# A change to a kernel

A Trainium2 kernel in raw Bass. Each change is traced through the code before it is run; then its result is given, and at the end why.

## The inputs

From the reference program:

~~~python
D_MODEL = 2048
BATCH = 1
SEQ = 256
DEPTH = 1
MEM_LEN = 256
CHUNK = 64
EPS = 1e-6
GLA_HEADS = 4
GLA_DK = D_MODEL // 16
GLA_DV = D_MODEL // 8
GLA_QK = GLA_HEADS * GLA_DK
GLA_V = GLA_HEADS * GLA_DV
GLA_RANK = 16
GLA_TAU = 16.0
GDN_HEADS = 8
GDN_DK = D_MODEL // 16
GDN_DV = D_MODEL // 16
GDN_QK = GDN_HEADS * GDN_DK
GDN_V = GDN_HEADS * GDN_DV
CONV_W = 4
XA_HEADS = 4
XA_DH = D_MODEL // 8
XA_W = XA_HEADS * XA_DH
N_BRANCH = 3
D_FF = ((8 * D_MODEL // 3 + 255) // 256) * 256
IN_SIZES = (GLA_QK, GLA_QK, GLA_V, GLA_RANK, GLA_V,
            2 * GDN_QK + GDN_V, GDN_HEADS, GDN_HEADS, GDN_V,
            XA_W, N_BRANCH * D_MODEL)
W_IN_COLS = sum(IN_SIZES)
kernel_name = "hybrid_gla_gdn_memxattn_macaron"
_drawn_inputs = setup_inputs
def setup_inputs(seed: int = 0) -> dict:
    key = jax.random.key(seed)
    ks = iter(list(jax.random.split(key, 40)))
    L = DEPTH
    def dense(shape, fan_in):
        return jax.random.normal(next(ks), shape, jnp.float32) * (fan_in ** -0.5)
    def gain(n):
        return 1.0 + 0.02 * jax.random.normal(next(ks), (L, n), jnp.float32)
    x = jax.random.normal(next(ks), (BATCH, SEQ, D_MODEL), jnp.float32)
    mem = jax.random.normal(next(ks), (BATCH, MEM_LEN, D_MODEL), jnp.float32)
    dt = jnp.exp(jax.random.uniform(next(ks), (L, GDN_HEADS), jnp.float32,
                                    jnp.log(1e-3), jnp.log(1e-1)))
    gdn_dt_bias = dt + jnp.log(-jnp.expm1(-dt))
    gdn_a_log = jnp.log(jax.random.uniform(next(ks), (L, GDN_HEADS), jnp.float32, 1.0, 16.0))
    return {
        "x": x,
        "mem": mem,
        "n_ffn1_pre": gain(D_MODEL),
        "w_ffn1_gu": dense((L, D_MODEL, 2 * D_FF), D_MODEL),
        "w_ffn1_down": dense((L, D_FF, D_MODEL), D_FF),
        "n_ffn1_post": gain(D_MODEL),
        "n_mix_pre": gain(D_MODEL),
        "w_in": dense((L, D_MODEL, W_IN_COLS), D_MODEL),
        "gla_w_lr2": dense((L, GLA_RANK, GLA_QK), GLA_RANK),
        "gla_b_lr": 0.1 * jax.random.normal(next(ks), (L, GLA_QK), jnp.float32),
        "gla_norm": gain(GLA_DV),
        "gdn_conv": dense((L, CONV_W, 2 * GDN_QK + GDN_V), CONV_W),
        "gdn_a_log": gdn_a_log,
        "gdn_dt_bias": gdn_dt_bias,
        "gdn_norm": gain(GDN_DV),
        "mem_norm": gain(D_MODEL),
        "w_mem_kv": dense((L, D_MODEL, 2 * XA_W), D_MODEL),
        "w_up_gla": dense((L, GLA_V, D_MODEL), GLA_V),
        "w_up_gdn": dense((L, GDN_V, D_MODEL), GDN_V),
        "w_up_xa": dense((L, XA_W, D_MODEL), XA_W),
        "w_out": dense((L, D_MODEL, D_MODEL), D_MODEL),
        "n_mix_post": gain(D_MODEL),
        "n_ffn2_pre": gain(D_MODEL),
        "w_ffn2_gu": dense((L, D_MODEL, 2 * D_FF), D_MODEL),
        "w_ffn2_down": dense((L, D_FF, D_MODEL), D_FF),
        "n_ffn2_post": gain(D_MODEL),
    }
def setup_inputs(seed=0):
    import zlib
    import numpy as np
    out = dict(_drawn_inputs(seed))
    spreads = {}
    factors = {'n_ffn1_pre': 2.868,
     'n_ffn1_post': 4.085,
     'gla_norm': 132.684,
     'gdn_norm': 132.445,
     'mem_norm': 29.717,
     'n_mix_post': 3.944,
     'n_ffn2_pre': 18.825,
     'n_ffn2_post': 93.76,
     'gla_b_lr': 2.807}
    for name, (base, spread) in spreads.items():
        noise = np.random.default_rng([zlib.crc32(name.encode()), seed]).standard_normal(out[name].shape)
        drawn = base * np.exp(spread * noise) if base else spread * noise
        out[name] = __import__('jax').numpy.asarray(drawn.astype(out[name].dtype))
    for name, factor in factors.items():
        out[name] = (out[name] * factor).astype(out[name].dtype)
    return out
~~~

## The kernel

This version passes the check below. Parts that the changes do not touch are left out, as marked.

~~~python
import math
import concourse.bass as bass
from concourse import mybir
from contextlib import ExitStack
D = 2048
SEQ = 256
P = 128
NT = SEQ // P
D_FF = ((8 * D // 3 + 255) // 256) * 256
CW = 512
UK = 2
RING = 4
RAW = 2 * RING
LOOK = RING
EPS = 1e-6
GLA_H, GLA_DK, GLA_DV = 4, D // 16, D // 8
# ... lines 17 to 19 left out
GLA_QK, GLA_V, RANK = GLA_H * GLA_DK, GLA_H * GLA_DV, 16
# ... lines 21 to 38 left out
KT_F = D_FF // P
KT_O = GLA_V // P
U_D, U_F, U_O = KT_D // UK, KT_F // UK, KT_O // UK
# ... lines 42 to 48 left out
UB, QB = {}, {}
# ... lines 50 to 66 left out
T_X, T_U, T_M3, T_H2 = 0, 4, 8, 9
R_X, R_MEM, R_D1, R_H1, R_OUT, R_H2, R_D2 = range(7)
LOADED = 48
NORMS = [(R_X, None), (R_MEM, None), (R_D1, None), (R_H1, None), (R_OUT, 0), (R_OUT, 1), (R_H2, None), (R_D2, 0), (R_D2, 1)]
# ... lines 71 to 77 stand in the diff
        "pe_once": ("small_done", "small_rows", "lrT_done", "gsum_done"),
        "dve_once": ("wsm_lo", "beta", "a_bias", "softplus_sum", "logdecay", "g_hi", "g_lo", "g_out", "g_rest", "neg_beta", "eye")}
ACT_GROUP = ("qexp_ready", "dec_ready", "xq_ready", "sq_ready", "sq_hi", "rn_log", "rn_ready", "xa_exp",
             "kb_ready", "probT_ready", "xa_hi", "gqk_ready", "lsl_ready", "bias_c", "gxe_ready", "wT_ready", "attx_ready",
             "state_ready", "gsq_ready", "osq_ready", "gln", "oln", "grn_ready", "orn_ready")
LOG_SCALE = -0.5 * math.log(GDN_D)
def hybrid_layer(nc, a, out, h_dram, mk_dram, mv_dram):
# ... lines 85 to 91 left out
    with ExitStack() as ctx:
        def sb(name, shape, dt=fp32):
            return ctx.enter_context(nc.sbuf_tensor(name, shape, dt))
        def overlay(*groups):
            made = {}
            most, size = 0, {fp32: 4, f32r: 4, mybir.dt.bfloat16: 2}
            for group in groups:
                total = 0
                with ExitStack() as c:
                    for name, shape, dt in group:
                        made[name] = c.enter_context(nc.sbuf_tensor(name, shape, dt))
                        n = size[dt]
                        for s in shape[1:]:
                            n *= s
                        total += -(-n // 32) * 32
                most = max(most, total)
            sb("held_" + groups[0][0][0], [P, most // 4])
            return made
        sems = {}
        def sem(name):
            if name not in sems:
                sems[name] = ctx.enter_context(nc.semaphore(name))
            return sems[name]
# ... lines 115 to 122 left out
        whi = sb("whi", [P, RING, UK, CW], f32r)
        ov = overlay([("raw", [P, RAW, UK, CW], fp32)], [("wlo", [P, RAW, UK, CW], f32r)])
        raw, wlo = ov["raw"], ov["wlo"]
        ov = overlay(
            [("act_hi", [P, KT_F, SEQ], f32r), ("act_lo", [P, KT_F, SEQ], f32r)],
            [("u_hi", [P, KT_D, SEQ], f32r), ("u_lo", [P, KT_D, SEQ], f32r),
             ("o_hi", [P, 3, KT_O, SEQ], f32r), ("o_lo", [P, 3, KT_O, SEQ], f32r),
             ("msum", [P, NT, CW], fp32), ("mtmp", [P, NT, CW], fp32)],
            [("below", [P, 2 * KT_D, SEQ], fp32), ("mkn", [P, NT, CW], fp32), ("mvn", [P, NT, CW], fp32),
             ("mkT", [P, 4, SEQ], fp32), ("wsm", [P, KT_D, 32], fp32), ("wsm2", [P, KT_D, 64], f32r),
             ("small_T", [64, SEQ], fp32)],
# ... lines 134 to 141 stand in the diff
        mkn, mvn, mkT, wsm, wsm2 = (ov[k] for k in ("mkn", "mvn", "mkT", "wsm", "wsm2"))
        wsmh, wsml = wsm2[:, :, 0:32], wsm2[:, :, 32:64]
        small_T, vec, convn, post_a = ov["small_T"], ov["vec"], ov["convn"], ov["post_a"]
        res_mix, post_mix = ov["res_mix"], ov["post_mix"]
        U4 = [P, 4, P]
        ov = overlay(
# ... lines 148 to 158 left out
            [("res_ffn2", [P, NT, D], fp32), ("post_ffn2", [P, D], fp32)])
        zbh, zbl, sqh, sql = (ov[k] for k in ("zbh", "zbl", "sqh", "sql"))
        x_hi, x_lo = ov["x_hi"], ov["x_lo"]
        m_turned, m_swapped = ov["m_turned"][:, :], ov["m_swapped"][:, :]
        block_res, block_post = (None, res_mix, ov["res_ffn2"]), (None, post_mix, ov["post_ffn2"])
        sq, decT, dec, zb, kbn, kend, qe = (ov[k] for k in ("sq", "decT", "dec", "zb", "kbn", "kend", "qe"))
        zg, gqk, cb, xqT, ge, gq = (ov[k] for k in ("zg", "gqk", "cb", "xqT", "ge", "gq"))
        att, rg, mkh, mvh = (ov[k] for k in ("att", "rg", "mkh", "mvh"))
        attx = cb[:, 0, :]
        pairs, att0, att1 = att[:, 0, :, :], att[:, 1, 0, :], att[:, 1, 1, :]
        own = xqT[:, 0, :].rearrange("p (t n) -> p t n", n=P)
        ov = overlay(
            [("nat", [P, NT, D], fp32), ("res", [P, 2, NT, CW], fp32)],
            [("pr", [P, 4, NT, CW], fp32), ("yr", [P, 10, SEQ], fp32)],
# ... lines 173 to 185 stand in the diff
            return v[:, 2 * SEVEN_AT[0]:2 * SEVEN_AT[0] + N7 * step, :].rearrange("p (s k) n -> p s k n", k=step)[:, :, 0:UK, :]
        def gate_t(t):
            return nat[:, t, 0:CW]
        def up_t(t):
            return nat[:, t, CW:2 * CW]
# ... lines 191 to 223 left out
        blk = sb("blk", [P, 6, P], mybir.dt.bfloat16)
# ... lines 225 to 240 left out
        rsw = sb("rsw", [P, 7, NT])
        rs = sb("rs", [P, 7, NT])
        bias_c = sb("bias_c", [P, 1])
        mx = sb("mx", [P, 4, NT])
# ... lines 245 to 252 stand in the diff
            return mix[:, b, :].rearrange("p (u n) -> p u n", n=P)
        def m2(b):
            return mix[:, b, :].rearrange("p (u n) -> p u n", n=SEQ)
        def units(w):
            return w.rearrange("(u k p) n -> u p k n", k=UK, p=P)
# ... lines 258 to 266 left out
        hi_ready, lo_ready, unit_used = sem("hi_ready"), sem("lo_ready"), sem("unit_used")
        raw_full = [sem(f"raw_full{s}") for s in range(RAW)]
# ... lines 269 to 272 left out
        def at(base, i, per, j):
            return base + i * per + j
        def per_chunk(f, i, per, j):
            return at((f * (N_GU - 1) - 1) * per, i, per, j)
        def sevens(f, i, s, per, j):
            return at((f * (N_GU - 1) - 1) * N7 * per, i, N7 * per, s * per + j)
# ... lines 279 to 285 left out
        def swap_act(n):
            nc.gpsimd.wait_ge(sem("act_turned"), n + 1)
            nc.gpsimd.wait_ge(sem("act_lo"), n + 1)
            swap_quarters(swapped, turned, sem("act_swapped"))
# ... lines 290 to 305 left out
        def _(sp):
            def load(n, j, pieces):
                s = j % RAW
                if not isinstance(n, int) or n >= RAW:
                    sp.wait_ge(unit_used, n - RAW + 1)
                col, left = 0, LOADED
                for src in pieces:
# ... lines 313 to 315 left out
                    sp.dma_start(raw[:, s, :, col:col + w], src).then_inc(raw_full[s], inc)
# ... lines 317 to 404 left out
        def _(pl):
# ... lines 406 to 452 left out
            def rsqrt(k, half=False, t=None):
# ... lines 454 to 457 left out
                pl.tensor_scalar(rsw[:, k, ts], ssum[:, k, ts], f / D, f * EPS, ALU.mult, ALU.add).then_inc(sem("norm_mean"), 1)
# ... lines 459 to 470 left out
            def fetch_block(b, post):
                pl.dma_start(block_post[b][:, :], post.broadcast_to([P, D])).then_inc(sem("post_in"), 16)
# ... lines 473 to 506 left out
            pl.dma_start(wsm[:, :, 0:RANK], w_all[:, :, IN_LR:IN_LR + RANK]).then_inc(sem("small_in"), 16)
            pl.dma_start(wsm[:, :, RANK:32], w_all[:, :, IN_B:IN_B + 2 * GDN_H]).then_inc(sem("small_in"), 16)
# ... lines 509 to 525 left out
            for g in range(NG):
# ... lines 527 to 542 left out
                pl.tensor_tensor(zg4, zg4, dnorm[:, :].unsqueeze(1).broadcast_to([P, 4, P]), ALU.mult).then_inc(sem("zg_ready"), 1)
# ... lines 544 to 559 left out
                for i in range(BLOCK - 1):
# ... lines 561 to 564 left out
                    pl.tensor_tensor(xcol[:, :, i + 1:], xcol[:, :, i + 1:], term[:, :, i + 1:], ALU.subtract).then_inc(sem("substituted"), 1)
# ... lines 566 to 583 left out
        def _(pe):
            def unit(n, j, hi, lo, k0, par, first, last, before):
                s, l = j % RING, j % RAW
                pe.wait_ge(lo_ready, n + 1)
# ... lines 588 to 602 left out
            def front(f, q):
                n0, tq = UB[f"gu{f + 1}"], (T_X, T_H2)[f]
                if f == 1:
                    pe.wait_ge(acc_out[0], q)
                for t in range(NT):
                    for j in range(SKEW):
                        if t == 0:
                            pe.wait_ge(lo_ready, n0 + j + 1)
# ... lines 611 to 623 left out
            def back(n0, j0, count, hi, lo, par, after=None):
                for t in range(NT):
                    for j in range(count - SKEW, count):
                        if t == 0:
                            pe.wait_ge(lo_ready, n0 + j + 1)
# ... lines 629 to 648 left out
            def gu(f, i, first):
# ... lines 650 to 661 left out
                for half in range(2):
                    chunk(at(base, i, 2 * U_D, half * U_D), half * U_D, U_D, x_hi, x_lo, half, q + i, between,
# ... lines 664 to 668 left out
            def quads(f, i):
                base, qa = UB[f"gu{f + 1}"], QB[f"gu{f + 1}"] // 2
                freed = {(0, 0): (sem("gate_row"), at(f * N_GU, i, 1, 0)), (0, 1): (acc_out[0], qa + i),
                         (1, 0): (sem("up_row"), at(f * N_GU, i, 1, 0)), (1, 1): (acc_out[1], qa + i)}
                def eight(q):
                    for c in range(2):
                        j = 2 * q + c
                        pe.wait_ge(lo_ready, at(base, i, 2 * U_D, j) + 1)
                        for t in range(NT):
                            if q == 0:
                                pe.wait_ge(*freed[c, t])
                            for k in range(UK):
                                rows, cols = UK * q + k, slice(t * P, (t + 1) * P)
                                ins = products(acc[:, c, t, :], (x_hi[:, rows, cols], x_lo[:, rows, cols]),
                                               (whi[:, j % RING, k, :], wlo[:, j % RAW, k, :]),
                                               q == 0 and k == 0, q == QUADS - 1 and k == UK - 1)
                            if q == QUADS - 1 and t == 0:
                                ins.then_inc(sem("row_done"), 1)
                        ins.then_inc(unit_used, 1)
                def seven(q, s):
# ... lines 689 to 695 stand in the diff
                        pe.wait_ge(sem("side_lo"), f + 1)
                        if f == 0:
                            pe.wait_ge(sem("vecT_ready"), 3)
                    pe.wait_ge(lo_ready, at(base, i, 2 * U_D, g) + 1)
                    products(mix[:, 0, :], x(0, TOP), w(g, 0), first, last)
                    products(acc[:, 0, 0, :], x(1, TOP), w(g, 1), False, False).then_inc(unit_used, 1)
                    pe.wait_ge(lo_ready, at(base, i, 2 * U_D, u) + 1)
                    products(mix[:, 3, :], extra(1), w(u, 0), first, last)
                    products(acc[:, 1, 0, :], extra(2), w(u, 1), False, False).then_inc(unit_used, 1)
                    pe.wait_ge(sem("sum_lo"), sevens(f, i, s, 1, 1))
                    products(mix[:, 1, :], x(0, BOTTOM), total(0), first, last)
                    products(mix[:, 2, :], extra(0), total(1), first, last)
                    products(acc[:, 0, 1, :], x(1, BOTTOM), total(2), False, False).then_inc(sem("sum_used"), 1)
                for q in range(QUADS):
                    if q in SEVEN_AT:
                        seven(q, SEVEN_AT.index(q))
# ... lines 712 to 786 left out
            def mixer_steps(slot, g):
# ... lines 788 to 791 left out
                need = lambda name, n=None: pe.wait_ge(*(in_group(name, g) if n is None else (sem(name), n)))
# ... lines 793 to 857 left out
                for i, l in enumerate(LEVELS):
                    if j == 6 + 2 * l:
                        need("xt_ready", g * 3 + i + 1)
                        need("lleft_ready", g * 3 + i + 1)
                        for h in range(2):
                            two = slice(2 * h, 2 * h + 2)
# ... lines 864 to 882 left out
                if j == 10:
                    need("gqk_ready")
                    nc.tensor.matmul(mix[:, 3, 0:SEQ], lr2g[:, :], lrT[:, :], start=True, stop=True).then_inc(sem("gla_lr"), 1)
# ... lines 886 to 991 left out
        def _(ac):
            act = nc.scalar.activation
            def split(n, per_i, j):
                i, n0, per = per_i
                if isinstance(n, int):
                    l, loads = (n + LOOK) % RAW, (n + LOOK) // RAW + 1
                else:
                    l, loads = (n0 + j + LOOK) % RAW, i * (per // RAW) + ((n0 + j + LOOK) // RAW + 1)
                ac.wait_ge(raw_full[l], loads * LOADED)
                ac.wait_ge(unit_used, n + 1)
                act(whi[:, l % RING], raw[:, l], ACT.Copy).then_inc(hi_ready, 1)
# ... lines 1003 to 1007 left out
            def squares(k, c, src):
                for t in range(NT):
# ... lines 1010 to 1012 left out
                    act(junk[:, :], src[:, t, :], ACT.Square, accum_out=ssp[:, k, t, c:c + 1]).then_inc(sem("squared"), 1)
            def square_rows(n, b, t):
# ... lines 1015 to 1020 left out
                act(junk[:, :], acc[:, 1, t, :], ACT.Square, accum_out=ssp[:, k, t, 3:4]).then_inc(sem("squared"), 1)
            def square_product(n, par, b, c):
                k = (None, R_OUT, R_D2)[b]
                ac.wait_ge(unit_used, n + 1)
                for t in range(NT):
# ... lines 1026 to 1028 left out
                    act(junk[:, :], acc[:, par, t, :], ACT.Square, accum_out=ssp[:, k, t, c:c + 1]).then_inc(sem("squared"), 1)
# ... lines 1030 to 1040 left out
            def upper(tq, dst, pair, gain=None, scale=1.0):
                v = mix[:, 2 * pair:2 * pair + 2, :].rearrange("p b (k s) -> p (b k) s", s=SEQ)
                ac.wait_ge(t_done, tq + 1)
                if gain is None:
                    act(dst, v, ACT.Copy, scale=scale).then_inc(t_hi, 2)
# ... lines 1046 to 1052 left out
            def upper_act(n, dst):
                ac.wait_ge(sem("act_swapped"), 256 * n + 256)
                act(blocks(dst), swapped.rearrange("p (q b l) -> p b q l", q=4, l=32), ACT.Copy).then_inc(sem("act_hi"), 1)
# ... lines 1056 to 1059 left out
            def take_out(n, par, dst, k):
                ac.wait_ge(unit_used, n + 1)
                for t in range(NT):
                    ins = act(dst[:, t, :], acc[:, par, t, :], ACT.Copy, scale=rs[:, k, t:t + 1])
                ins.then_inc(acc_out[par], 1)
            def gu(f, i, first):
                n0, q = UB[f"gu{f + 1}"], QB[f"gu{f + 1}"] // 2
                def tasks(j):
# ... lines 1068 to 1072 left out
                    if first and f == 0 and j == U_D:
                        ac.wait_ge(sem("vecT_done"), 2)
                        act(vecT[:, KT_D:], mix[:, 3, KT_D:4 * KT_D + 4], ACT.Copy).then_inc(sem("vecT_ready"), 1)
                        act(convT[:, :, :, :].rearrange("p a b c -> p (a b c)"), mix[:, 3, P:P + TAPS * 24],
                            ACT.Copy).then_inc(sem("vecT_ready"), 1)
                        ac.wait_ge(sem("vecT_ready"), 3)
                    if j == U_D - 1:
                        ac.wait_ge(sem("norm_rs"), norm_at((R_X, R_H2)[f]))
                        ac.wait_ge(t_lo, half_tiles((T_X, T_H2)[f] + 4))
                        if f == 1:
                            ac.wait_ge(sem("h_stored"), 8 * 16)
                        ac.wait_ge(unit_used, at(n0, i, 2 * U_D, j) + 1)
                        for t in range(NT):
                            act(gate_t(t), acc[:, 0, t, :], ACT.Silu,
                                scale=rs[:, (R_X, R_H2)[f], t:t + 1]).then_inc((sem("gate_row"), acc_out[0])[t], 1)
                    if j == 13:
# ... lines 1089 to 1095 stand in the diff
                def silu(t):
                    act(gate_t(t), gate_t(t), ACT.Silu, scale=rs[:, (R_X, R_H2)[f], t:t + 1]).then_inc(sem("gated"), 1)
                for j in range(2 * U_D):
                    s = SEVEN_AT.index((j + LOOK) // 2) if (j + LOOK) // 2 in SEVEN_AT else None
                    if s is not None and j % 2:
                        ac.wait_ge(sem("sums"), sevens(f, i, s, 4, 3))
                    split(at(n0, i, 2 * U_D, j), (i, n0, 2 * U_D), j)
                    if s is not None and j % 2:
                        ac.wait_ge(sem("sums"), sevens(f, i, s, 4, 4))
                        act(wsum_hi[:, :, :], wsum[:, :, :], ACT.Copy).then_inc(sem("sum_hi"), 1)
                    if j == UPPER_AT:
                        upper_act(f * N_GU - 1 + i, act_hi[:, ds(i * 4 - 4, 4), :])
                    if j == 2 * SEVEN_AT[-1]:
                        ac.wait_ge(unit_used, at(n0, i, 2 * U_D, j) + 1)
                        ac.wait_ge(sem("product"), at(f * N_GU, i, 1, 0))
                        act(gate_t(0), mix[:, 0, :], ACT.Copy).then_inc(sem("first_copied"), 1)
                    if j == 2 * U_D - 2:
                        ac.wait_ge(sem("gate_row"), at(f * N_GU, i, 1, 1))
                        silu(0)
                        ac.wait_ge(acc_out[0], at(q, i, 1, 1))
# ... lines 1116 to 1118 left out
            def down(f):
                n0, q = UB[f"down{f + 1}"], QB[f"down{f + 1}"] // 2
                def tasks(j):
# ... lines 1122 to 1127 left out
                    if f == 0 and j + 2 * U_F * i - MEM_TIME in MEM_AT:
                        c = MEM_AT.index(j + 2 * U_F * i - MEM_TIME)
                        ac.wait_ge(*rows_swapped(R_MEMORY + c))
                        upper_turned(x_hi[:, 4 * c:4 * c + 4, :], swapped, 2 * KT_D + 4 * c, sem("rows_hi"))
# ... lines 1132 to 1147 left out
            def memory():
                def tasks(j):
# ... lines 1150 to 1156 left out
                    if j == SPLIT_SMALL:
                        ac.wait_ge(sem("small_in"), 6 * 16)
                        act(wsmh, wsm[:, :, :], ACT.Copy).then_inc(once("wsm_hi")[0], 1)
# ... lines 1160 to 1174 left out
            def small_steps(j):
                if j == 0:
                    ac.wait_ge(*once("small_done"))
                    act(small_T[:, :], mix[0:64, 0, 0:SEQ], ACT.Copy).then_inc(once("small_T_ready")[0], 1)
                if j == 2:
# ... lines 1180 to 1185 left out
                    act(stw[:, 0], small[:, :, RANK:RANK + GDN_H], ACT.Tanh, scale=0.5).then_inc(once("tanh_b")[0], 1)
                if j == 3:
                    ac.wait_ge(*once("lrT_done"))
                    act(lrT[:, :], mix[0:RANK, 1, 0:SEQ], ACT.Copy).then_inc(once("lrT_ready")[0], 1)
# ... lines 1190 to 1199 left out
            def mixer_steps(slot, g):
# ... lines 1201 to 1203 left out
                need = lambda name, n=None: ac.wait_ge(*(in_group(name, g) if n is None else (sem(name), n)))
# ... lines 1205 to 1217 left out
                if j == 2:
# ... lines 1219 to 1222 left out
                    act(xqT[:, :, :], m2(3), ACT.Copy).then_inc(in_group("xq_ready")[0], 1)
                    need("conv_done", g * 3 + 1)
                    act(conv[:, 0:2, :], conv[:, 0:2, :], ACT.Silu).then_inc(sem("conv_silu"), 1)
                if j == 3:
# ... lines 1227 to 1233 left out
                    act(sqh[:, :, :], sq[:, :, :], ACT.Copy).then_inc(in_group("sq_hi")[0], 1)
# ... lines 1235 to 1247 left out
                if j == 6:
# ... lines 1249 to 1254 left out
                    act(probT[:, :, :], m2(3), ACT.Copy).then_inc(in_group("probT_ready")[0], 1)
                if j == 7:
                    need("xa_o")
                    act(o_hi[:, 2, ds(g * 2, 2), :], m2(3), ACT.Copy).then_inc(in_group("xa_hi")[0], 1)
                if j == 9:
                    need("gla_in")
                    act(gqk[:, 0, :], m2(3)[:, 0, :], ACT.Copy, scale=GLA_DK ** -0.5)
                    act(gqk[:, 1, :], m2(3)[:, 1, :], ACT.Copy).then_inc(in_group("gqk_ready")[0], 1)
# ... lines 1263 to 1269 left out
                for i, l in enumerate(LEVELS):
                    if j == 6 + 2 * l:
                        need("ux_done", g * 3 + i + 1)
                        act(tinv, m4(2)[:, 0:2, :], ACT.Copy).then_inc(sem("tinv_ready"), 1)
                for n in range(4):
                    if j == 11 + 2 * n:
                        lo = 1 if n == 0 else 0
                        need("gd_ready", g * 4 + n + 1)
                        act(ge[:, lo:2, :], ge[:, lo:2, :], ACT.Abs).then_inc(sem("gabs"), 1)
                        need("gabs", g * 4 + n + 1)
                        act(ge[:, lo:2, :], ge[:, lo:2, :], ACT.Exp, scale=-1.0 / GLA_TAU).then_inc(sem("gexp"), 1)
                if j == 19:
                    need("gla_s", g * 4 + 4)
                    act(bias_c[:, :], cb[:, 0, P - 1:P], ACT.Copy, scale=1.0 / GLA_TAU).then_inc(in_group("bias_c")[0], 1)
# ... lines 1284 to 1286 left out
                if j == 20:
                    need("gdn_uw")
                    act(wTn, m4(2)[:, 0:2, :], ACT.Copy).then_inc(in_group("wT_ready")[0], 1)
                if j == 21:
                    need("gla_x")
                    act(attx, mix[:, 3, 0:P], ACT.Copy).then_inc(in_group("attx_ready")[0], 1)
                    need("gdn_s")
                    act(state, m4(1)[:, 0:2, :], ACT.Copy).then_inc(in_group("state_ready")[0], 1)
# ... lines 1295 to 1387 left out
            act(vecT[:, 0:KT_D], mix[:, 3, 0:KT_D], ACT.Copy).then_inc(sem("vecT_ready"), 1)
            ac.wait_ge(sem("vecT_ready"), 1)
            for s in range(RING):
# ... lines 1391 to 1393 left out
                act(whi[:, s], raw[:, s], ACT.Copy).then_inc(hi_ready, 1)
# ... lines 1395 to 1417 left out
        def _(ve):
            tt, stt, ts = nc.vector.tensor_tensor, nc.vector.scalar_tensor_tensor, nc.vector.tensor_scalar
            def split(n, j):
                l = (n + LOOK) % RAW if isinstance(n, int) else (j + LOOK) % RAW
                ve.wait_ge(hi_ready, n + LOOK + 1)
                tt(wlo[:, l], raw[:, l], whi[:, l % RING].bitcast(fp32), ALU.subtract).then_inc(lo_ready, 1)
# ... lines 1424 to 1428 left out
            def lower(tq, dst, dst_hi, pair, gain=None, scale=None):
                v = mix[:, 2 * pair:2 * pair + 2, :].rearrange("p b (k s) -> p (b k) s", s=SEQ)
                hi = dst_hi.bitcast(fp32)
# ... lines 1432 to 1460 left out
            def norm_sum(k, t=None):
                ts = slice(0, NT) if t is None else slice(t, t + 1)
                ve.wait_ge(sem("squared"), 8 * k + 8 - (t == 0))
                nc.vector.tensor_reduce(ssum[:, k, ts], ssp[:, k, ts], AXX, ALU.add).then_inc(sem("norm_sum"), 1)
            def residual_rows(b, t, c):
# ... lines 1466 to 1470 left out
                ins = stt(nat[:, t, cs], nat[:, t, cs], rs[:, k, t:t + 1], block_res[b][:, t, cs], ALU.mult, ALU.add)
                ins.then_inc(sem("h_first" if t == 0 else "h_ready"), 1)
            def residual(b, k, c):
# ... lines 1474 to 1481 left out
                tt(nat[:, :, cs], nat[:, :, cs], res[:, c % 2], ALU.add).then_inc(sem("h_ready"), 1)
            def gu(f, i, first):
                n0, q = UB[f"gu{f + 1}"], QB[f"gu{f + 1}"] // 2
                k = (R_X, R_H2)[f]
                def tasks(j):
                    if first and j == 1:
                        first_lower(f, 2)
                    if first and j == 4:
                        first_lower(f, 3)
                    if first and j == 6:
                        norm_sum(k)
                    if j == 11:
                        sides(f)
                    if j == 14:
# ... lines 1496 to 1503 stand in the diff
                        ve.wait_ge(acc_out[0], q + i + 1)
                        for t in range(NT):
                            stt(up_t(t), acc[:, 1, t, :], rs[:, k, t:t + 1], gate_t(t), ALU.mult,
                                ALU.mult).then_inc((sem("up_row"), acc_out[1])[t], 1)
                        ve.wait_ge(acc_out[1], q + i + 1)
                        nc.vector.engine_nop().then_inc(sem("product"), 1)
                slots(n0, i, 2 * U_D, tasks)
            def sides(f):
                xh, xl = seven_rows(x_hi).bitcast(fp32), seven_rows(x_lo).bitcast(fp32)
                a11, a12, a21, a22 = (a_sum[:, :, k, cols] for cols in (TOP, BOTTOM) for k in range(UK))
                step = lambda n: ve.wait_ge(sem("side"), 5 * f + n)
# ... lines 1515 to 1518 left out
                tt(a_sum, xh, xl, ALU.add).then_inc(sem("side"), 1)
                step(1)
                tt(side[:, :, 3, :], a21, a22, ALU.subtract).then_inc(sem("side"), 1)
                tt(side[:, :, 1, :], a21, a11, ALU.subtract).then_inc(sem("side"), 1)
                step(2)
                tt(side[:, :, 0, :], a11, side[:, :, 3, :], ALU.subtract).then_inc(sem("side"), 1)
                step(4)
                tt(side[:, :, 2, :], a12, side[:, :, 0, :], ALU.subtract).then_inc(sem("side"), 1)
            def quads(f, i):
                n0, q = UB[f"gu{f + 1}"], QB[f"gu{f + 1}"] // 2
                k = (R_X, R_H2)[f]
                def weight_sums(j, s):
                    g, u = (j + LOOK) % RAW, (j + LOOK + 1) % RAW
                    for l in (g, u):
                        loads = i * (2 * U_D // RAW) + ((n0 + j + LOOK) // RAW + 1)
# ... lines 1534 to 1536 left out
                    tt(wsum[:, 0, :], raw[:, g, 0, :], raw[:, u, 0, :], ALU.add).then_inc(sem("sums"), 1)
                    ve.wait_ge(sem("sums"), sevens(f, i, s, 4, 1))
                    tt(wsum[:, 1, :], wsum[:, 0, :], raw[:, u, 1, :], ALU.add).then_inc(sem("sums"), 1)
                    tt(raw[:, u, 0, :], raw[:, u, 0, :], raw[:, u, 1, :], ALU.add).then_inc(sem("sums"), 1)
# ... lines 1541 to 1546 stand in the diff
                    if j == LOWER_AT:
                        rows = ds(i * 4 - 4, 4)
                        lower_act(f * N_GU - 1 + i, act_lo[:, rows, :], act_hi[:, rows, :])
                    if j == 2 * SEVEN_AT[-1] + 2:
                        ve.wait_ge(sem("sum_used"), sevens(f, i, N7 - 1, 1, 1))
                        ve.wait_ge(sem("first_copied"), per_chunk(f, i, 1, 1))
                        tt(up_t(0), mix[:, 2, :], gate_t(0), ALU.subtract).then_inc(sem("combined"), 1)
                        ve.wait_ge(sem("combined"), per_chunk(f, i, 4, 1))
                        tt(gate_t(1), mix[:, 3, :], up_t(0), ALU.add).then_inc(sem("combined"), 1)
                    if j == 2 * SEVEN_AT[-1] + 3:
                        tt(up_t(0), mix[:, 1, :], up_t(0), ALU.add).then_inc(sem("combined"), 1)
                        ve.wait_ge(sem("combined"), per_chunk(f, i, 4, 2))
                        tt(up_t(1), mix[:, 1, :], gate_t(1), ALU.add).then_inc(sem("combined"), 1)
                    if j == 2 * U_D - 2:
                        ve.wait_ge(sem("row_done"), per_chunk(f, i, 2, 1))
                        tt(gate_t(0), acc[:, 0, 0, :], gate_t(0), ALU.add).then_inc(sem("gate_row"), 1)
                        ve.wait_ge(unit_used, at(n0, i, 2 * U_D, j) + 1)
                        tt(gate_t(1), acc[:, 0, 1, :], gate_t(1), ALU.subtract).then_inc(acc_out[0], 1)
                    if j == 2 * U_D - 1:
                        ve.wait_ge(sem("row_done"), per_chunk(f, i, 2, 2))
                        ve.wait_ge(sem("combined"), per_chunk(f, i, 4, 4))
                        tt(up_t(0), acc[:, 1, 0, :], up_t(0), ALU.add).then_inc(sem("up_row"), 1)
                        ve.wait_ge(unit_used, at(n0, i, 2 * U_D, j) + 1)
                        tt(up_t(1), acc[:, 1, 1, :], up_t(1), ALU.add).then_inc(acc_out[1], 1)
                for j in range(2 * U_D):
                    tasks(j)
# ... lines 1573 to 1579 stand in the diff
                ve.wait_ge(sem("gated"), per_chunk(f, i, 2, 2))
                ve.wait_ge(acc_out[1], at(q, i, 1, 1))
                for t in range(NT):
                    ins = stt(up_t(t), up_t(t), rs[:, k, t:t + 1], gate_t(t), ALU.mult, ALU.mult)
# ... lines 1584 to 1595 left out
            def turn(f, n, ready):
# ... lines 1597 to 1599 left out
                for t in range(NT):
                    ins = nc.vector.transpose(turned.rearrange("p (j k t l) -> p t k j l", j=4, t=NT, l=32)[:, t],
                                              nat[:, t, CW:2 * CW].rearrange("p (k j l) -> p k j l", j=4, l=32))
                ins.then_inc(sem("act_turned"), 1)
            def lower_act(n, dst, hi):
                ve.wait_ge(sem("act_hi"), n + 1)
                v = lambda t: t.rearrange("p k (t q l) -> p (k t) q l", t=NT, l=32)
                tt(v(dst), swapped.rearrange("p (q b l) -> p b q l", q=4, l=32), v(hi).bitcast(fp32),
                   ALU.subtract).then_inc(sem("act_lo"), 1)
# ... lines 1609 to 1634 left out
            def down(f):
                n0, q = UB[f"down{f + 1}"], QB[f"down{f + 1}"] // 2
                def tasks(j):
# ... lines 1638 to 1643 left out
                    if f == 0 and j + 2 * U_F * i in MEM_AT:
                        c = MEM_AT.index(j + 2 * U_F * i)
                        ve.wait_ge(sem(f"res_in{c % 2}"), 16 * (c // 2 + 1))
                        turn_rows(turned, res[:, c % 2], sem("rows_turned"))
                    if f == 0 and j + 2 * U_F * i - MEM_TIME in MEM_AT:
# ... lines 1649 to 1651 left out
                        lower_turned(x_lo[:, rows, :], x_hi[:, rows, :], swapped, 2 * KT_D + 4 * c, sem("rows_lo"))
# ... lines 1653 to 1658 left out
            def memory():
                def tasks(j):
# ... lines 1661 to 1678 left out
                    if j == SPLIT_SMALL:
                        ve.wait_ge(*once("wsm_hi"))
                        tt(fold[:, :], ident[0:64, 0:32], ident[0:64, 32:64], ALU.add)
                        tt(wsml, wsm[:, :, :], wsmh.bitcast(fp32), ALU.subtract).then_inc(once("wsm_lo")[0], 1)
                slots(UB["mem"], 0, 4 * U_D, tasks)
            def small_steps(j):
                if j == 2:
                    ve.wait_ge(*once("tanh_b"))
                    ts(st[:, 2], stw[:, 0], 0.5, 0.5, ALU.mult, ALU.add).then_inc(once("beta")[0], 1)
                    tt(stw[:, 1], small[:, :, RANK + GDN_H:32], dtb[:, :].unsqueeze(1).broadcast_to([P, NT, GDN_H]),
                       ALU.add).then_inc(once("a_bias")[0], 1)
                if j == 4:
                    ve.wait_ge(*once("softplus"))
                    stt(stw[:, 2], stw[:, 1], 0.0, stw[:, 2], ALU.max, ALU.add).then_inc(once("softplus_sum")[0], 1)
# ... lines 1693 to 1699 left out
                    tt(st[:, 6], st[:, 0], ghr[:, :, :].bitcast(fp32), ALU.subtract).then_inc(once("g_lo")[0], 1)
                    ve.wait_ge(*once("g_lo"))
                if j == 8:
# ... lines 1703 to 1706 left out
                    tt(stw[:, 0], mix[:, 2, 16:32].rearrange("p (t h) -> p t h", t=NT), st[:, 1], ALU.subtract).then_inc(once("g_rest")[0], 1)
# ... lines 1708 to 1710 left out
                    nc.vector.tensor_reduce(eye[:, :], ident.rearrange("p (o c) -> p c o", c=BLOCK), AXX, ALU.add).then_inc(once("eye")[0], 1)
                    ve.wait_ge(*once("eye"))
            def mixer_steps(slot, g):
# ... lines 1714 to 1716 left out
                need = lambda name, n=None: ve.wait_ge(*(in_group(name, g) if n is None else (sem(name), n)))
# ... lines 1718 to 1745 left out
                if j == SPLIT_SUMS:
                    need("sq_hi")
                    tt(sql[:, :, :], sq[:, :, :], sqh[:, :, :].bitcast(fp32), ALU.subtract).then_inc(sem("sq_split"), 1)
# ... lines 1749 to 1791 left out
                for i, l in enumerate(LEVELS):
# ... lines 1793 to 1796 left out
                    if j == 7 + 2 * l:
                        need("xz_done", g * 3 + i + 1)
                        upper = halves(xinv, l, 1)
                        tt(upper, upper, m4(1)[:, 0:2, :].rearrange("p h (t b m) -> p (h t) b m", t=NT, m=1 << l),
                           ALU.subtract).then_inc(sem("x_ready"), 1)
                        if i < 2:
                            left(i + 1)
                if j == 8:
                    need("xa_hi")
                    tt(o_lo[:, 2, ds(g * 2, 2), :], m2(3), o_hi[:, 2, ds(g * 2, 2), :].bitcast(fp32), ALU.subtract).then_inc(sem("xa_lo"), 1)
                if j == 10:
                    need("lsl", g * 2 + 1)
                    ts(lsn, mix[:, 3, 0:SEQ], blr[:, 0:1], 0.0, ALU.add, ALU.min).then_inc(sem("lsn_ready"), 1)
# ... lines 1810 to 1817 left out
                for n in range(4):
# ... lines 1819 to 1826 left out
                    if j == 13 + 2 * n:
# ... lines 1828 to 1832 left out
                        if n == 3:
                            need("att_ready", g * 4 + 4)
                            tt(pairs[:, 0, :], pairs[:, 0, :], pairs[:, 1, :], ALU.add).then_inc(sem("pairs_ready"), 1)
# ... lines 1836 to 1856 left out
                if j == 20:
# ... lines 1858 to 1862 left out
                    tt(att[:, 1], att[:, 1], own, ALU.add).then_inc(sem("att_sum"), 1)
# ... lines 1864 to 1873 left out
                if j == 23:
                    need("gsq_ready")
                    nc.vector.tensor_reduce(gss[:, :], gq[:, :, :], AXX, ALU.add).then_inc(sem("gss_ready"), 1)
                    need("osq_ready")
                    nc.vector.tensor_reduce(oss[:, :], osq[:, :, :], AXX, ALU.add).then_inc(sem("oss_ready"), 1)
# ... lines 1879 to 2035 left out
~~~

## The check

Each version is built for the chip and then run in the instruction-level simulator with its race detector on. The run must end, and the outputs must be finite and agree with the reference within bounds. A version can fail by a data race, a semaphore race, a deadlock, NaN or inf, wrong values, a read of memory that it has not written, or a refusal by the build. The simulator fills memory that was never written with NaN and refuses most reads of bytes that still belong to an earlier tile. The race detector takes semaphore waits and drains, with what follows from them, as order. Queue order serves between TensorE's matmuls and transposes, except in the row-tile case below; on another engine it does not order a compute instruction's write after an earlier compute instruction's read, whatever the distance. It also counts as data races, when nothing orders them, two engines on one PSUM bank and 32-partition quadrant, reads included; two matmuls from different row tiles of one tiling mode into one bank and quadrant; and two Pool instructions in which different Q7 cores both read or both write the same 16 partitions, the cores being counted from each operand's start partition. A wait on an engine's compute instruction covers its earlier compute instructions. Most reads of SBUF or PSUM bytes last written under another tensor's name are refused, padding included.

## Change 1, to the kernel above

~~~diff
--- before.py
+++ after.py
@@ -71,7 +71,7 @@
 SKEW = RING
 QUADS = U_D
 TURN_AT, UPPER_AT, LOWER_AT = 2, 11, 12
-SEVEN_AT = (2, 5)
+SEVEN_AT = (2, 4, 6)
 N7 = len(SEVEN_AT)
 SPLIT_SMALL = 20
 ONCE = {"act_once": ("wsm_hi", "small_T_ready", "small_out", "tanh_b", "lrT_ready", "softplus", "exp_g", "exp_rest"),
@@ -134,8 +134,8 @@
             [("below_post", [P, 80, SEQ], fp32), ("post_a", [P, 2, CW], fp32)],
             [("res_mix", [P, NT, D], fp32), ("post_mix", [P, D], fp32)],
             [("vec", [4 * KT_D + 4, P], fp32), ("convn", [TAPS * 24, P], fp32)],
-            [("below_sh", [P, KT_F - 4, SEQ], fp32), ("side_hi", [P, N7, 3, P], f32r), ("below_pad", [P, 1, SEQ], fp32),
-             ("below_sl", [P, KT_F - 4, SEQ], fp32), ("side_lo", [P, N7, 3, P], f32r)])
+            [("below_sh", [P, KT_F - 4, SEQ], fp32), ("side_hi", [P, 8, P], f32r),
+             ("below_sl", [P, KT_F - 4, SEQ], fp32), ("side_lo", [P, 8, P], f32r)])
         side_hi, side_lo = ov["side_hi"], ov["side_lo"]
         act_hi, act_lo, u_hi, u_lo = ov["act_hi"], ov["act_lo"], ov["u_hi"], ov["u_lo"]
         o_hi, o_lo, msum, mtmp = ov["o_hi"], ov["o_lo"], ov["msum"], ov["mtmp"]
@@ -173,13 +173,13 @@
             [("gates", [P, 6, NT, CW], fp32)],
             [("below_wsum", [P, NT, D], fp32), ("wsum", [P, 3, CW], fp32), ("wsum_hi", [P, 3, CW], f32r)],
             [("below_norms", [P, 26, SEQ], fp32), ("gnorm", [P, GLA_DV], fp32), ("dnorm", [P, GDN_D], fp32)],
+            [("below_side", [P, NT, D], fp32), ("below_side2", [P, 3, CW], fp32), ("side", [P, N7, 4, P], fp32)],
             [("below_wsl", [P, NT, D], fp32), ("wsum_lo", [P, 3, CW], f32r)])
         nat, res, pr, yr, gates = (ov[k] for k in ("nat", "res", "pr", "yr", "gates"))
         wsum, wsum_hi, wsum_lo = ov["wsum"], ov["wsum_hi"], ov["wsum_lo"]
-        gnorm, dnorm = ov["gnorm"], ov["dnorm"]
+        gnorm, dnorm, side = ov["gnorm"], ov["dnorm"], ov["side"]
         turned, swapped = nat[:, 0, D // 2:D], nat[:, 1, D // 2:D]
-        a_sum = turned.rearrange("p (s k n) -> p s k n", s=N7, k=UK)
-        side = swapped.rearrange("p (s m n) -> p s m n", s=N7, n=P)
+        a_sum = wsum[:, :, :].rearrange("p s (k n) -> p s k n", k=UK)
         TOP, BOTTOM = slice(0, P), slice(P, 2 * P)
         def seven_rows(v):
             step = 2 * (SEVEN_AT[1] - SEVEN_AT[0])
@@ -245,8 +245,18 @@
         oss = sb("oss", [P, 4])
         gss = sb("gss", [P, NT])
         lr2g = sb("lr2g", [RANK, P])
-        ov = overlay([("junk", [P, CW], mybir.dt.bfloat16)], [("lrT", [RANK, SEQ], fp32)])
+        ov = overlay([("junk", [P, CW], mybir.dt.bfloat16)], [("lrT", [RANK, SEQ], fp32)],
+                     [("last_side_hi", [P, P], f32r), ("last_side_lo", [P, P], f32r)])
         junk, lrT = ov["junk"], ov["lrT"]
+        last_side = ov["last_side_hi"], ov["last_side_lo"]
+        def side_tile(s, m):
+            n = 3 * s + m
+            return (side_hi[:, n, :], side_lo[:, n, :]) if n < 8 else (last_side[0][:, :], last_side[1][:, :])
+        def side_parts():
+            two = lambda v: v[:, 0:6, :].rearrange("p (s m) n -> p s m n", m=3)
+            return ((two(side_hi), two(side_lo), side[:, 0:2, 0:3, :]),
+                    (side_hi[:, 6:8, :], side_lo[:, 6:8, :], side[:, 2, 0:2, :]),
+                    (last_side[0][:, :], last_side[1][:, :], side[:, 2, 2, :]))
         acc = ctx.enter_context(nc.psum_tensor("acc", [P, 2, NT, CW], fp32))
         mix = ctx.enter_context(nc.psum_tensor("mix", [P, 4, CW], fp32))
         def m4(b):
@@ -689,7 +699,7 @@
                     g, u = 2 * q, 2 * q + 1
                     first, last = s == 0, s == N7 - 1
                     x = lambda k, cols: (x_hi[:, UK * q + k, cols], x_lo[:, UK * q + k, cols])
-                    extra = lambda m: (side_hi[:, s, m, :], side_lo[:, s, m, :])
+                    extra = lambda m: side_tile(s, m)
                     w = lambda j, k: (whi[:, j % RING, k, :], wlo[:, j % RAW, k, :])
                     total = lambda m: (wsum_hi[:, m, :], wsum_lo[:, m, :])
                     if first:
@@ -1089,7 +1099,9 @@
                         ac.wait_ge(unit_used, at(n0, i, 2 * U_D, j) + 1)
                         ac.wait_ge(sem("side"), 5 * f + 5)
                         act(seven_rows(x_hi)[:, :, 0, BOTTOM], side[:, :, 3, :], ACT.Copy)
-                        act(side_hi[:, :, :, :], side[:, :, 0:3, :], ACT.Copy).then_inc(sem("side_hi"), 1)
+                        for hi, lo, v in side_parts():
+                            ins = act(hi, v, ACT.Copy)
+                        ins.then_inc(sem("side_hi"), 1)
                 slots(n0, i, 2 * U_D, tasks)
             def quads(f, i):
                 n0, q = UB[f"gu{f + 1}"], QB[f"gu{f + 1}"] // 2
@@ -1496,8 +1508,9 @@
                         ve.wait_ge(sem("side_hi"), f + 1)
                         tt(seven_rows(x_lo)[:, :, 0, BOTTOM], side[:, :, 3, :],
                            seven_rows(x_hi)[:, :, 0, BOTTOM].bitcast(fp32), ALU.subtract)
-                        tt(side_lo[:, :, :, :], side[:, :, 0:3, :], side_hi[:, :, :, :].bitcast(fp32),
-                           ALU.subtract).then_inc(sem("side_lo"), 1)
+                        for hi, lo, v in side_parts():
+                            ins = tt(lo, v, hi.bitcast(fp32), ALU.subtract)
+                        ins.then_inc(sem("side_lo"), 1)
                     if j == 2 * U_D - 1:
                         ve.wait_ge(sem("norm_rs"), norm_at(k))
                         ve.wait_ge(unit_used, at(n0, i, 2 * U_D, j) + 1)
@@ -1541,6 +1554,11 @@
                     ve.wait_ge(sem("sums"), sevens(f, i, s, 4, 2))
                     tt(wsum[:, 2, :], wsum[:, 1, :], raw[:, g, 1, :], ALU.add).then_inc(sem("sums"), 1)
                     ve.wait_ge(sem("sums"), sevens(f, i, s, 4, 4))
+                def split_pair(n, j):
+                    g = (j + LOOK) % RAW - 1
+                    ve.wait_ge(hi_ready, n + LOOK + 1)
+                    tt(wlo[:, g:g + 2], raw[:, g:g + 2], whi[:, g % RING:g % RING + 2].bitcast(fp32),
+                       ALU.subtract).then_inc(lo_ready, 2)
                 def tasks(j):
                     if j == TURN_AT:
                         turn(f, f * N_GU - 1 + i, at(f * N_GU, i, 1, 0))
@@ -1573,7 +1591,10 @@
                     s = SEVEN_AT.index((j + LOOK) // 2) if (j + LOOK) // 2 in SEVEN_AT else None
                     if s is not None and j % 2 == 0:
                         weight_sums(j, s)
-                    split(at(n0, i, 2 * U_D, j), j)
+                    if s is not None:
+                        split(at(n0, i, 2 * U_D, j), j)
+                    elif j % 2:
+                        split_pair(at(n0, i, 2 * U_D, j), j)
                     if s is not None and j % 2:
                         ve.wait_ge(sem("sum_hi"), sevens(f, i, s, 1, 1))
                         tt(wsum_lo[:, :, :], wsum[:, :, :], wsum_hi[:, :, :].bitcast(fp32), ALU.subtract).then_inc(sem("sum_lo"), 1)
~~~

### Trace

1. Hunks in order.
 - `SEVEN_AT` becomes (2, 4, 6), so `N7` is 3.
 - `side_hi`/`side_lo` become eight tiles of 128 columns, and the pad goes.
 - `side` moves from `nat`'s second half to a named overlay entry, and `a_sum` becomes a view of `wsum`.
 - `last_side_hi`/`last_side_lo` join the `junk`/`lrT` overlay, with helpers `side_tile` and `side_parts`.
 - PE: `extra` goes through `side_tile`.
 - ACT and DVE: the side split is three instructions, with the increment on the last.
 - DVE: `split_pair` makes two units' `wlo` in one instruction, with `lo_ready` +2, outside the sevens' slots.
 - Implicitly, every `2 * SEVEN_AT[-1]` goes from 10 to 12.

2. Indices. U_D is 8, with 16 units to a chunk. In `seven_rows`, step = 2*(4-2) = 4, the rows are 4 to 15, and three groups of four are cut to two: rows 4,5, 8,9 and 12,13. `x_hi[:, UK * q + k]` for q = 2, 4, 6 names the same rows. `a_sum` is [P, 3, 2, 256], the shape of `xh`. This closes.

3. Side tiles. KT_F is 44. `below_sh` holds 40*1024 = 40960 bytes and `side_hi` 8*512 = 4096, so the sum is 45056. `side_lo` starts at 45056+40960 = 86016 and ends at 90112, the old extent of `act_hi` plus `act_lo`. The tiles now cover row 43 of `act_hi` too. `upper_act` in `quads` writes rows `ds(i * 4 - 4, 4)`; the final four rows belong to the last chunk's product, which comes after the last seven. `n = 3*s+m` runs 0 to 8, and n = 8 goes to `last_side`. `side_parts` covers 0:6, then 6:8, then the ninth. This closes.

4. Does `junk` clobber `last_side`? `junk` is 1024 bytes, and the two last tiles are 512 each. `squares` writes `junk`. DVE's `norm_sum(k)` at j == 6 waits `sem("squared")` for the eight squares of that input. `sides(f)` follows at j = 11, and ACT writes the tiles only after `sem("side"), 5 * f + 5`. The printed squares that follow belong to products after the gate and up chunks. `lrT` belongs to the mixer. No conflict shows in the printed lines.

5. `side` and `a_sum` placement. `below_side` is 16384 bytes and `below_side2` 6144, so `side` lies at 22528 to 28672, exactly over `wsum_hi`; `a_sum` is `wsum` itself. Does the first `weight_sums` (i = 1, j = 0) overwrite them early? ACT has read `side` before `side_hi`; DVE waits `side_hi` before the lower split. ACT's first `wsum_hi` write waits `sums`, DVE increments that come after those splits, and a wait covers earlier instructions. DVE's rewrite of `wsum` follows its wait on `side_hi`, which follows all five `side` increments, so the `a_sum` reads are finished. `res`, `yr`, `gates`, `gnorm` and `dnorm` overlap this range, as they overlapped `wsum` and `wsum_hi` already. The waits at the head of `sides` are left out.

6. `split_pair`. Sevens take j = 0,1, 4,5 and 8,9. The pairs run at odd j: j = 3 gives l = 7, g = 6; j = 7 gives l = 3, g = 2; j = 11 gives g = 6; j = 13 gives g = 0; j = 15 gives g = 2. `g % RING` is 2, 2, 2, 0, 2, and neither slice wraps. `hi_ready >= n + LOOK + 1` covers both halves. Can the delay hang? ACT's split at j waits for unit j to be used, and unit j was prepared four slots before. At odd j the units through j+2 have their lower parts. The count per chunk stays 16. No cycle.

7. Seven spacing. At j = 4 DVE forms the second sums. The seven at q = 2 needs units 4 and 5 and the first `sum_lo`, all made in slots 0 and 1. So its `sum_used` can arrive. The exact wait before `wsum` is rewritten is in left-out lines 1534 to 1536.

8. Recombination after the last seven. On ACT, j == 12 now copies `mix[:, 0, :]` to `gate_t(0)`. Unit 12 used follows the stop of bank 0, so that is sound. On DVE the two blocks move from j = 12 and 13 to j = 14 and 15, which are also `2 * U_D - 2` and `2 * U_D - 1`.
 At j = 14 the stream is now:
 - `tt(up_t(0), mix[:, 2, :], gate_t(0), ALU.subtract)`, `combined` 1;
 - wait `combined` 1;
 - `tt(gate_t(1), mix[:, 3, :], up_t(0), ALU.add)`, `combined` 2;
 - wait `row_done` first count;
 - `tt(gate_t(0), acc[:, 0, 0, :], gate_t(0), ALU.add)`;
 - wait `unit_used` for unit 14;
 - `tt(gate_t(1), acc[:, 0, 1, :], gate_t(1), ALU.subtract)`.

9. What orders the last read and write of `gate_t(1)` after its write by the second `combined` instruction? Formerly `ve.wait_ge(sem("combined"), per_chunk(f, i, 4, 2))` stood in the j = 13 block, ahead of j = 14. That wait is now at j = 15, behind the dependent instruction. The `combined` 1 wait covers only the first of the pair. `row_done` comes from PE's q = 7 products, and `unit_used` 15 from unit 14's products. Unit 14's lower part was made at DVE slot 11, so neither PE event waits for the slot-14 DVE write. No drain stands between.

10. Does queue order serve? The check gives queue order to TensorE alone. The Trainium skill's Vector engine page says that the DRAIN after each op does not make a same-engine read-after-write safe without a semaphore; it also says that one intervening DVE op removed the staleness measured on silicon. The `gate_t(0)` instruction does intervene, so the chip might give right values. The detector counts waits and drains. The kernel itself waits in such a case: `wsum[:, 2, :]` reads `wsum[:, 1, :]` across one intervening `tt` and still waits `sums` 2. So the pair on `gate_t(1)`, a write then a read and overwrite, is unordered.

11. j = 15. `tt(up_t(0), mix[:, 1, :], up_t(0))` follows j = 14's reader of `up_t(0)`, the second `combined` instruction, with no wait on `combined` 2 before it either, but that also held at old slots 12 and 13 as far as the printed lines show. Slots there were separated by a split waiting `hi_ready`, and whether that chain covered the read depends on ACT: ACT's later split waits only on `unit_used` and `raw_full`, not on that instruction. The passing version may owe its order to left-out lines around `raw`. In j = 15 itself `combined` 2 and 4 are then awaited, so the rest closes.

12. Correction to step 11: `up_t(0)` was in the same relation before the change, so it carries no weight. The finding of step 9 is new, lies in every quads chunk from i = 1, and needs no timing: the wait is behind its dependent instruction. Layout, counts, slots and operands otherwise close. The forecast is a data race on `gate_t(1)` on DVE; the remaining doubt is whether the detector accepts the intervening instruction as distance for a read after a write.

Verdict before the run: it fails with a data race (chance of passing: 21 in 100).

### Result

The version failed with a data race.

~~~text
RaceCondition: Single-core race (core 0)
WRITE(x_hi) without proper synchronization with prior op READ(x_hi) which is PE instruction #214, but this WRITE is only synchronized with PE instructions through #209.
Prior Instruction I-3278 :  PE Matmult out=[dt.float32@acc_set+1536:[[2048, 128], [1, 512]]] in=[dt.float32r@wlo_set+6144:[[8192, 128], [1, 512]], dt.float32r@x_hi_set+3200:[[4096, 128], [1, 128]]] start_tensor_calc=False stop_tensor_calc=False tile_size=(128, 128) tile_position=(0, 0) 
Current Instruction I-10601 : ACT Activation wait:S[side]>=5 out=[dt.float32r@x_hi_set+1152:[[4096, 128], [1024, 3], [1, 128]]] in=[dt.float32@side_set+384:[[1536, 128], [512, 3], [1, 128]], 0, 1, 0] func=ActivationFunctionType.Copy 
~~~

## Trying a fix

PE #214 reads x_hi+3200 = 12*256+128, row 12, BOTTOM, with wlo+6144 (slot 6) into acc[:, 1, 1, :]: unit 14 of the first chunk. ACT's write from +1152 covers rows 4, 8, 12, but `if j == 13:` waits only through unit 13, hence #209. `SEVEN_AT = (2, 4, 6)` set this off: the last pair was rows 10, 11, unit 13. The write must follow unit U_D + SEVEN_AT[-1] = 14; DVE's x_lo write then follows through `side_hi`. The same slip lies in `quads`: the `+ 3` block now runs after slot 14 has overwritten gate_t(1), which it must read first. It joins slot 14, with `combined` 2 before up_t(0) is rewritten and 4 before gate_t(1) is; step 9's pair is thereby ordered too.

~~~diff
--- before.py
+++ after.py
@@ -1096,5 +1096,5 @@
                             act(gate_t(t), acc[:, 0, t, :], ACT.Silu,
                                 scale=rs[:, (R_X, R_H2)[f], t:t + 1]).then_inc((sem("gate_row"), acc_out[0])[t], 1)
-                    if j == 13:
+                    if j == U_D + SEVEN_AT[-1]:
                         ac.wait_ge(unit_used, at(n0, i, 2 * U_D, j) + 1)
                         ac.wait_ge(sem("side"), 5 * f + 5)
@@ -1572,7 +1572,6 @@
                         ve.wait_ge(sem("combined"), per_chunk(f, i, 4, 1))
                         tt(gate_t(1), mix[:, 3, :], up_t(0), ALU.add).then_inc(sem("combined"), 1)
-                    if j == 2 * SEVEN_AT[-1] + 3:
+                        ve.wait_ge(sem("combined"), per_chunk(f, i, 4, 2))
                         tt(up_t(0), mix[:, 1, :], up_t(0), ALU.add).then_inc(sem("combined"), 1)
-                        ve.wait_ge(sem("combined"), per_chunk(f, i, 4, 2))
                         tt(up_t(1), mix[:, 1, :], gate_t(1), ALU.add).then_inc(sem("combined"), 1)
                     if j == 2 * U_D - 2:
@@ -1580,4 +1579,5 @@
                         tt(gate_t(0), acc[:, 0, 0, :], gate_t(0), ALU.add).then_inc(sem("gate_row"), 1)
                         ve.wait_ge(unit_used, at(n0, i, 2 * U_D, j) + 1)
+                        ve.wait_ge(sem("combined"), per_chunk(f, i, 4, 4))
                         tt(gate_t(1), acc[:, 0, 1, :], gate_t(1), ALU.subtract).then_inc(acc_out[0], 1)
                     if j == 2 * U_D - 1:
~~~

ACT now writes rows 4, 8 and 12 after unit 14. That unit's lower part comes from DVE slot 10, and ACT's split at 14 awaits the same count, so no cycle appears. In `quads` all four `combined` results precede the overwrite of gate_t(1), with unchanged counts and no added space. The doubt is a hidden fault: `side` and `wsum` over `res`, `last_side` under `junk`, or the left-out waits in `sides` and `weight_sums`. Chance of passing: 73 in 100.

The patched version passed the check.

The pass confirms that waiting for unit 14 cures the reported race. In `quads` the new slot and waits also fit the code, but no run tested them alone. The second addition block gives up its separate slot. The lower task's literal `if j == 14:` could be tied to `SEVEN_AT` as well; its order comes through `side_hi`. The try's "DVE slot 10" rests on the left-out `slots`, and its match of #209 to the end of unit 13 on the left-out body of `chunk`. The patched version was not run on a chip.

## Why change 1 failed

By the check, a write must be ordered after another engine's earlier read by waits or drains, or by what follows from them, and a wait on a PE instruction covers only PE instructions up to that one. With (2, 5) the literal 13 named exactly the unit that last read the rewritten rows. The Trainium skill's architecture page calls unsynchronised access by two engines a real hazard, so a chip could multiply by a rewritten row too (not run).

The trace in hindsight. Right outcome, wrong cause: steps 9 and 12 blamed `gate_t(1)` on DVE, while the message names ACT against PE on `x_hi`. No step recounted the literal 13.

Step 12, "Layout, counts, slots and operands otherwise close", is false: in the first chunk ACT's write at slot 13 does not wait for the unit that still reads row 12.

Step 11, "so the rest closes", is false: at j = 15 `up_t(1)` adds `gate_t(1)` after slot 14 has replaced it with `acc` minus itself, so values would be wrong even with every wait in place (not run).

Step 6, "prepared four slots before", is false for the even unit of a pair: in `quads` unit 14 is prepared at slot 11, three before.

Step 9's missing wait on `combined` is real in the code, but no run reported it; the patched version has neither this fault nor the wrong order of step 11. Steps 5, 7 and 11 leaned on left-out lines.

To carry over. When a change moves an index list such as `SEVEN_AT`, recompute each literal slot number guarding the rows it names, and replay the order of tasks whose slots derive from it against tasks at fixed slots.
